# A change to a kernel

A Trainium2 kernel in Tile for eight cores. Each change is traced through the code before it is run; then its result is given, and at the end why.

## The inputs

From the reference program:

~~~python
D_MODEL = 1024
BATCH = 1
SEQ = 512
DEPTH = 2
CHUNK = 128
D_SGU = D_MODEL
SGU_GROUPS = 8
SGU_GC = D_SGU // SGU_GROUPS
D_POOL = D_MODEL
POOL_WINDOWS = (2, 4, 8, 16)
POOL_GROUPS = len(POOL_WINDOWS)
POOL_GC = D_POOL // POOL_GROUPS
D_CONV = D_MODEL
CONV_WIDTH = 31
N_BRANCH = 3
D_FF = -(-8 * D_MODEL // (3 * 256)) * 256
EPS = 1e-6
OFF_U = 0
OFF_V = OFF_U + D_SGU
OFF_POOL = OFF_V + D_SGU
OFF_GLU = OFF_POOL + D_POOL
OFF_GATE = OFF_GLU + 2 * D_CONV
D_IN = OFF_GATE + N_BRANCH * D_MODEL
kernel_name = "hybrid_sgu_pool_conv_adaln_block"
_drawn_inputs = setup_float32
def setup_float32(seed: int = 0) -> dict:
    key = jax.random.key(0)
    ks = jax.random.split(key, 32)
    L, D = DEPTH, D_MODEL
    def nrm(k, shape, scale):
        return jax.random.normal(k, shape, dtype=jnp.float32) * scale
    return {
        "x": nrm(ks[0], (BATCH, SEQ, D), 1.0),
        "c": nrm(ks[1], (BATCH, D), 1.0),
        "w_ada": nrm(ks[2], (L, D, 6 * D), 0.5 * D ** -0.5),
        "b_ada": nrm(ks[3], (L, 6 * D), 0.01),
        "g_mix": 1.0 + nrm(ks[4], (L, D), 0.1),
        "w_in": nrm(ks[5], (L, D, D_IN), D ** -0.5),
        "b_in": nrm(ks[6], (L, D_IN), 0.01),
        "sgu_ln_g": 1.0 + nrm(ks[7], (L, D_SGU), 0.1),
        "sgu_ln_b": nrm(ks[8], (L, D_SGU), 0.01),
        "sgu_w_s": nrm(ks[9], (L, SGU_GROUPS, CHUNK, CHUNK), 0.5 * CHUNK ** -0.5),
        "sgu_b_s": 1.0 + nrm(ks[10], (L, SGU_GROUPS, CHUNK), 0.1),
        "w_pa": nrm(ks[11], (L, D_SGU, D), D_SGU ** -0.5),
        "pool_w": nrm(ks[12], (L, POOL_GROUPS, POOL_GC, POOL_GC), POOL_GC ** -0.5),
        "pool_scale": 1.0 + nrm(ks[13], (L, D_POOL), 0.1),
        "w_pb": nrm(ks[14], (L, D_POOL, D), D_POOL ** -0.5),
        "conv_w": nrm(ks[15], (L, CONV_WIDTH, D_CONV), CONV_WIDTH ** -0.5),
        "conv_b": nrm(ks[16], (L, D_CONV), 0.01),
        "conv_ln_g": 1.0 + nrm(ks[17], (L, D_CONV), 0.1),
        "conv_ln_b": nrm(ks[18], (L, D_CONV), 0.01),
        "w_pc": nrm(ks[19], (L, D_CONV, D), D_CONV ** -0.5),
        "w_out": nrm(ks[20], (L, D, D), D ** -0.5),
        "g_ffn": 1.0 + nrm(ks[21], (L, D), 0.1),
        "w_ffn_in": nrm(ks[22], (L, D, 2 * D_FF), D ** -0.5),
        "w_ffn_out": nrm(ks[23], (L, D_FF, D), D_FF ** -0.5),
        "g_final": 1.0 + nrm(ks[24], (D,), 0.1),
    }
def setup_float32(seed=0):
    import zlib
    import numpy as np
    out = dict(_drawn_inputs(seed))
    spreads = {}
    factors = {'b_ada': 3.554,
     'b_in': 8.0,
     'sgu_ln_g': 8.0,
     'sgu_ln_b': 64.0,
     'sgu_b_s': 3.361,
     'conv_b': 8.0,
     'conv_ln_g': 3.247,
     'conv_ln_b': 42.214,
     'pool_scale': 3.109}
    for name, (base, spread) in spreads.items():
        noise = np.random.default_rng([zlib.crc32(name.encode()), seed]).standard_normal(out[name].shape)
        drawn = base * np.exp(spread * noise) if base else spread * noise
        out[name] = __import__('jax').numpy.asarray(drawn.astype(out[name].dtype))
    for name, factor in factors.items():
        out[name] = (out[name] * factor).astype(out[name].dtype)
    return out
def setup_inputs():
    return {k: jnp.asarray(v).astype(jnp.bfloat16) for k, v in setup_float32(0).items()}
~~~

## The kernel

This version passes the check below. Parts that the changes do not touch are left out, as marked.

~~~python
import numpy as np
import ml_dtypes
import concourse.bass as bass
from concourse import mybir
BF = mybir.dt.bfloat16
F32 = mybir.dt.float32
A = mybir.AluOpType
AF = mybir.ActivationFunctionType
AX = mybir.AxisListType
ALL8 = ("core_a", "core_b", "hbm")
L = 2
D = 1024
S = 512
P = 128
NH = 2
T = S // NH
NC = T // P
KT = 8
FF = 2816
FS = FF // 8
FM = ((0, 128), (128, 128), (256, 96))
EPS = 1e-6
WINS = (2, 4, 8, 16)
PAD = 32
# ... lines 25 to 68 left out
def kernel(tc, ins, outs):
    nc = tc.nc
    ET = mybir.EngineType
# ... lines 72 to 79 left out
    with tc.sbuf_pool(name="sb", bufs=1) as sb, tc.sbuf_pool(name="wk", bufs=2) as wk, \
            tc.psum_pool(name="mm", bufs=5) as mm, tc.psum_pool(name="ax", bufs=3) as ax, \
            tc.manual_schedule():
        def st(shape, dt, name, tag=""):
            return sb.tile(shape, dt, name=name, tag=tag)
        def pmm():
            return mm.tile([P, 512], F32, name="pmm", tag="pmm")
        def pax(dt=F32, n=512):
            return ax.tile([P, n], dt, name="pax", tag="pax")
# ... lines 89 to 104 left out
        Z = st([P, 4, PAD + S + 4], BF, "Z")
# ... lines 106 to 120 left out
        for idx, nm in ((40, "conv_b"), (41, "conv_ln_g"), (42, "conv_ln_b"), (43, "sgu_ln_g")):
            pdma(out=par[idx:idx + 65:64, :], in_=ins[nm])
        def late_params():
            for idx, nm in ((44, "sgu_ln_b"), (45, "g_ffn")):
                pdma(out=par[idx:idx + 65:64, :], in_=ins[nm])
            pdma(out=par[0:16, :], in_=ins["pool_scale"].rearrange("l (b c) -> (l b) c", c=P))
            pdma(out=par[47:48, :], in_=ins["g_final"].unsqueeze(0))
            pdma(out=wsg[:], in_=ins["sgu_w_s"].rearrange("l o t s -> t (l o) s"))
            pdma(out=bsrow[:], in_=ins["sgu_b_s"].rearrange("l o t -> o l t"))
            pdma(out=brep[:], in_=ins["sgu_ln_b"].partition_broadcast(P))
        pid = nc.sync.partition_id()
        ident = cst[:, 0:128]
        ones = cst[:, 128:256]
# ... lines 134 to 146 left out
        DEPTH = 2
        def paced(out_, in_):
            d = nc.sync.dma_start(out=out_, in_=in_)
            if len(chain) >= DEPTH:
                tc.add_manual_dep(d.ins, chain[-DEPTH].ins.name,
                                  mybir.DependencyInfo(mybir.DependencyClass.Sync, mybir.DependencyReason.DATA),
                                  reason="pace the weight loads")
            chain.append(d)
        def drip(n, key):
            for _ in range(n):
                if not queue:
                    return
                mark = len(chain)
                queue.pop(0)()
                for d in chain[mark:]:
                    tc.add_manual_dep(d.ins, ev[key].ins.name,
                                      mybir.DependencyInfo(mybir.DependencyClass.Sync, mybir.DependencyReason.DATA),
                                      reason="load behind an exchange")
        def alloc(l):
            lo = st([P, 4, KT, P], BF, f"w_inl{l}", "early0" if l else "")
            hi = st([P, 4, KT, P], BF, f"w_inh{l}", "early1" if l else "")
            w_in.append([lo[:, b] for b in range(4)] + [hi[:, b] for b in range(4)])
            w_in[l].append(lo)
            w_p.append([st([P, KT, P], BF, f"w_{n}{l}") for n in ("pa", "pb", "pc")])
            w_o.append(st([P, KT, P], BF, f"w_o{l}"))
            pw.append(st([P, 8, 256], BF, f"pw{l}", "pw"))
            w_fi.append(st([P, KT, 2, FS], BF, f"w_fi{l}", "early2" if l else ""))
            w_fo.append(st([P, 3, D], BF, f"w_fo{l}", "early3" if l else ""))
        def load_win(l, b):
            paced(w_in[l][b], win_v[l, :, :, b, bass.ds(pid, 1), :].rearrange("p k r c -> p k (r c)"))
        def load_ada(l, c0, c1):
            for a in range(c0, c1, 2048):
                paced(wada[l][:, a:a + 2048], ins["w_ada"][l][:, a:a + 2048])
        def load_pool(l):
            paced(pw[l][:], ins["pool_w"][l].rearrange("g (m p) c -> p (g m) c", p=P))
            paced(w_p[l][1][:], ins["w_pb"][l].rearrange("(k p) c -> p k c", p=P))
        def load_proj(l):
            paced(w_p[l][0][:], ins["w_pa"][l].rearrange("(p k) c -> p k c", k=KT))
            paced(w_p[l][2][:], ins["w_pc"][l].rearrange("(p k) c -> p k c", k=KT))
        def load_o(l):
            paced(w_o[l][:], ins["w_out"][l].rearrange("(p k) c -> p k c", k=KT))
        def ffn_parts(l):
            def fi(t, k):
                paced(w_fi[l][:, k:k + 4, t, :], wfi_v[l, :, k:k + 4, t, bass.ds(pid, 1), :].rearrange("p k r c -> p k (r c)"))
            return [lambda t=t, k=k: fi(t, k) for t in range(2) for k in (0, 4)] + [
                lambda: paced(w_fo[l][:, 0:2, :], ins["w_ffn_out"][l][0:256, :].rearrange("(k p) d -> p k d", p=P)),
                lambda: paced(w_fo[l][0:96, 2, :], ins["w_ffn_out"][l][256:352, :])]
        alloc(0)
        dma = nc.sync.dma_start
        def first_loads(after):
            dma(out=parb[:], in_=ins["b_in"].rearrange("l (b r c) -> (l b) r c", b=8, r=8)[:, bass.ds(pid, 1), :].rearrange("b r c -> b (r c)"))
            dma(out=par[46:46 + 65:64, :], in_=ins["g_mix"].rearrange("l (r c) -> l r c", c=P)[:, bass.ds(pid, 1), :].rearrange("l r c -> l (r c)"))
            load_win(0, 4)
            tc.add_manual_dep(chain[0].ins, after.ins.name,
# ... lines 201 to 225 left out
        AW = ((0, 16), (16, 48), (48, 96))
# ... lines 227 to 229 left out
        brb = [[st([P, KT, T], BF, f"br{i}{h}") for i in range(3)] for h in range(NH)]
        mgb = [st([P, KT, T], BF, f"mg{h}") for h in range(NH)]
        rsb = [brb[h][0] for h in range(NH)]
        sdb = [brb[h][1] for h in range(NH)]
        vstr = [st([P, 8, 2 * NC], F32, f"vstr{h}") for h in range(NH)]
        cstr = [st([P, 8, 2 * NC], F32, f"cstr{h}") for h in range(NH)]
        xstr = [st([P, 8, NC], F32, f"xstr{h}") for h in range(NH)]
        fin = [brb[h][2][:].rearrange("p r (j c) -> p r j c", c=P) for h in range(NH)]
        shared = ada_r + hbuf + sum(brb, []) + mgb + vstr + cstr + xstr
        flat = [brb[1][i][:].rearrange("p r f -> p (r f)") for i in range(3)]
        quart = [[flat[i][:, 1024 * q:1024 * q + 1024].rearrange("p (r f) -> p r f", f=P) for q in range(2)] for i in range(3)]
        xq = [st([P, 8, 1], F32, f"xq{q}") for q in range(2)]
        shared += xq
        nsem = 3 + NH * (L * 9 + (L - 1) + 1 + 2) + 3
        with tc.collective(replica_groups=[list(range(8))], shared_outs=[t[:] for t in shared], sems=nsem) as cc:
            semi = iter(cc.sems)
            def gather(dst, src, pat, **sizes):
                s = next(semi)
                inc = cc.remote_dma_broadcast_einops(dst, src, remote_sem=s, repeat=pat, sizes=sizes or None)
                cc.wait_inc(s, inc, acquire=[dst])
            def gather2(dst, src):
                gather(dst, src, "R p f -> S p R f")
            def gatherk(dst, src):
                gather(dst, src, "R (a j) f -> S (R a) j f", j=8)
            chalf = st([P, 1], F32, "chalf")
            cact = st([P, 1], BF, "cact")
            nc.scalar.activation(chalf[:], ccol[:], AF.Tanh, scale=0.5)
            ctmp = st([P, 1], F32, "ctmp")
            ada = st([P, 96], F32, "ada")
            def ada_part(i):
                a, b = AW[i]
                ps = pax()
                for g in range(a, b):
                    l, bb = divmod(g, 48)
                    nc.tensor.matmul(ps[:, g - a:g - a + 1], lhsT=wada[l][:, bb * P:(bb + 1) * P], rhs=cact[:], start=True, stop=True)
                cp = nc.vector.tensor_copy(ada_s[i][:], ps[:, 0:b - a])
                gather2(ada_r[i][:], ada_s[i][:])
                return cp
            def ada_sum(i):
                a, b = AW[i]
                t = wk.tile([P, b - a], F32, name="adat", tag="adat")
                nc.vector.tensor_reduce(t[:], ada_r[i][:].rearrange("p r k -> p k r"), AX.X, A.add)
                nc.vector.tensor_tensor(ada[:, a:b], t[:], p2[:, a:b], A.add)
            wst = [st([P, 32, 32], BF, f"wst{l}") for l in range(L)]
            def conv_taps(l):
                pq = pax()
                for i in range(4):
                    for j in range(4):
                        nc.tensor.matmul(pq[32 * i:32 * i + 32, 8 * j:8 * j + 8], lhsT=parc[:, 32 * j:32 * j + 32],
                                         rhs=cst[0:64, 288 + 32 * l + 8 * i:288 + 32 * l + 8 * i + 8], start=True, stop=True, tile_position=(0, 32 * i))
                return pq
            def conv_w(l, pq):
                ws = wk.tile([P, 8, 4], BF, name="ws", tag="ws")
                nc.vector.tensor_copy(ws[:], pq[:, 0:32].rearrange("p (j m) -> p m j", m=8))
                nc.vector.tensor_tensor(wst[l][:], mask32.unsqueeze(1).to_broadcast([P, 32, 32]),
                                        ws[:].rearrange("p m j -> p (m j)").unsqueeze(2).to_broadcast([P, 32, 32]), A.mult)
# ... lines 286 to 291 left out
            jk0 = wk.tile([P, D], BF, name="jk", tag="jk")
            jk1 = wk.tile([P, D], BF, name="jk", tag="jk")
            def x_r(hf):
                sl = slice(2 * hf, 2 * hf + 2)
                nc.vector.tensor_scalar(ms[:, sl], ss[:, sl], 1.0 / D, EPS, A.mult, A.add)
                nc.gpsimd.tensor_tensor(rr[:, sl], ms[:, sl], mhalf[:, 0:2], A.pow)
            def x_norm(hf):
                for k in range(2 * hf, 2 * hf + 2):
                    nc.vector.tensor_scalar(xn[:, k], xt[:, k], rr[:, k:k + 1], None, A.mult)
            def x_tr(hf):
                for q in range(2):
                    pt = mm.tile([P, 4, T], BF, name="pt", tag="pmm")
                    hp[hf, q] = pt
                    for kk in range(4):
                        kt = 4 * q + kk
                        for j in range(NC):
                            nc.tensor.transpose(pt[:, kk, j * P:(j + 1) * P], xn[:, 2 * hf + j, kt * P:(kt + 1) * P], ident)
            nc.scalar.activation(jk0[:], xt[:, 0], AF.Square, accum_out=ss[:, 0:1])
            nc.vector.scalar_tensor_tensor(jk1[:], xt[:, 1], 1.0, xt[:, 1], A.mult, A.mult, accum_out=ss[:, 1:2])
            nc.vector.scalar_tensor_tensor(ctmp[:], chalf[:], 1.0, ccol[:], A.add, A.mult)
            nc.vector.tensor_scalar(cact[:], ctmp[:], 0.5, None, A.mult)
            x_r(0)
            cp = ada_part(0)
            first_loads(cp)
            ppar = pax(BF, 1024)
            nc.tensor.transpose(ppar[:, 0:104], par2[:], ident[0:104, 0:104])
            nc.vector.tensor_copy(p2[:], ppar[:, 0:104])
            x_norm(0)
            x_tr(0)
            nc.scalar.activation(jk0[:], xt[:, 2], AF.Square, accum_out=ss[:, 2:3])
            pqc = conv_taps(0)
            ada_sum(0)
            gm0 = st([P, 8], F32, "gm0")
            nc.vector.scalar_tensor_tensor(gm0[:], ada[:, 8:16], 1.0, p2[:, 96:104], A.add, A.mult)
            def h_first(hf):
                for kk in range(4):
                    for q in range(2):
                        kt = 4 * q + kk
                        src = hp[hf, q][:, kk, :]
                        if q == 1:
                            nc.scalar.activation(hbuf[hf][:, kt], src, AF.Identity, bias=ada[:, kt:kt + 1], scale=gm0[:, kt:kt + 1])
                        else:
                            nc.vector.tensor_scalar(hbuf[hf][:, kt], src, gm0[:, kt:kt + 1], ada[:, kt:kt + 1], A.mult, A.add)
# ... lines 335 to 341 left out
            bi = st([P, L, 8], F32, "bi")
            pb_ = pax(BF, 1024)
            nc.tensor.transpose(pb_[:, 0:16], parb[:], ident[0:16, 0:16])
            nc.vector.tensor_copy(bi[:].rearrange("p l b -> p (l b)"), pb_[:, 0:16])
            nc.vector.tensor_scalar(hb[:].rearrange("p l b -> p (l b)"), pb_[:, 0:16], 0.5, None, A.mult)
# ... lines 347 to 350 left out
            def prm(l, idx, n=1):
                return pc[:, 64 * l + idx:64 * l + idx + n]
            def params():
                pp = pax(BF, 1024)
                nc.tensor.transpose(pp[:, 0:P], par[:], ident)
                nc.vector.tensor_copy(pc[:], pp[:, 0:P])
                for l in range(L):
                    nc.vector.tensor_scalar(clh[:, l], prm(l, 41, 2), 0.5, None, A.mult)
                    nc.vector.tensor_copy(psc[:, l], pp[:, 8 * l:8 * l + 8])
            def residual():
                for hf in range(NH):
                    pt = pax(BF, 1024)
                    for j in range(NC):
                        nc.tensor.transpose(pt[:, j * P:(j + 1) * P], xo[:, 2 * hf + j, :], ident)
                    nc.vector.tensor_copy(xr[hf][:], pt[:, 0:T])
            ow = st([P, 12], F32, "ow")
            gx = st([P, L, 2], F32, "gx")
            hg = st([P, L, 2], F32, "hg")
            def own_cols(a, b):
                t = wk.tile([P, 12, 8], F32, name="asel", tag="asel")
                nc.vector.tensor_tensor(t[:, a:b], ada[:].rearrange("p (a b) -> p a b", b=8)[:, a:b],
                                        onehot.unsqueeze(1).to_broadcast([P, b - a, 8]), A.mult)
                nc.vector.tensor_reduce(ow[:, a:b], t[:, a:b], AX.X, A.add)
            def ada_own(l):
                own_cols(2 if l == 0 else 6, 6 if l == 0 else 12)
                if l:
                    nc.vector.scalar_tensor_tensor(gx[:, l, 0:1], ow[:, 6 * l + 1:6 * l + 2], 1.0, prm(l, 46), A.add, A.mult)
                nc.vector.scalar_tensor_tensor(gx[:, l, 1:2], ow[:, 6 * l + 4:6 * l + 5], 1.0, prm(l, 45), A.add, A.mult)
                nc.vector.tensor_scalar(hg[:, l, 0:1], ow[:, 6 * l + 2:6 * l + 3], 0.5, None, A.mult)
                nc.vector.tensor_scalar(hg[:, l, 1:2], ow[:, 6 * l + 5:6 * l + 6], 0.5, None, A.mult)
# ... lines 381 to 383 left out
            def sgu_wT(l):
                pt = pax(BF, 1024)
                nc.tensor.transpose(pt[:, 0:P], wsg[:, l], ident)
                nc.vector.tensor_tensor(wT[:, l], pt[:, 0:P], triu, A.mult)
            def sgu_br(l):
                pb = pax()
                nc.tensor.matmul(pb[:, 0:P], lhsT=brep[:, l], rhs=wT[:, l], start=True, stop=False)
                nc.tensor.matmul(pb[:, 0:P], lhsT=ones[0:1, :], rhs=bsrow[:, l], start=False, stop=True)
                nc.vector.tensor_copy(br[:, l], pb[:, 0:P])
            def fold_t(l):
                pT = wk.tile([P, 4, 2, 256], BF, name="pT", tag="pT", bufs=1)
                for g in range(4):
                    pt = ax.tile([P, 2, 256], BF, name="pax", tag="pax")
                    for kt in range(2):
                        for mt in range(2):
                            nc.tensor.transpose(pt[:, kt, mt * P:(mt + 1) * P], pw[l][:, 2 * g + mt, kt * P:(kt + 1) * P], ident)
                    nc.vector.tensor_copy(pT[:, g], pt[:])
                wps = wk.tile([P, KT, P], BF, name="wps", tag="jk")
                nc.vector.tensor_tensor(wps[:], w_p[l][1][:], psc[:, l].unsqueeze(2).to_broadcast([P, KT, P]), A.mult)
                return pT, wps
            def fold_m(l, pT, wps):
                wpbf[l] = w_p[l][1]
                for g2 in range(2):
                    pf = pax()
                    for q in range(4):
                        g, mt = divmod(4 * g2 + q, 2)
                        for kt in range(2):
                            nc.tensor.matmul(pf[:, q * P:(q + 1) * P], lhsT=pT[:, g, kt, mt * P:(mt + 1) * P], rhs=wps[:, 2 * g + kt, :], start=(kt == 0), stop=(kt == 1))
                    nc.scalar.copy(wpbf[l][:, 4 * g2:4 * g2 + 4, :], pf[:].rearrange("p (q c) -> p q c", c=P))
# ... lines 413 to 418 left out
            def proj(l, hf, blk):
                ps = pmm()
                for n, kt in enumerate((0, 4, 1, 5, 2, 6, 3, 7)):
                    nc.tensor.matmul(ps[:, 0:T], lhsT=w_in[l][blk][:, kt], rhs=hbuf[hf][:, kt], start=(n == 0), stop=(n == KT - 1))
                return ps
            def s_glu(l, hf):
                ps = proj(l, hf, 4)
                th = wk.tile([P, T], BF, name="th", tag="th")
                nc.scalar.activation(th[:], ps[:, 0:T], AF.Tanh, scale=0.5, bias=hb[:, l, 4:5])
                ps = proj(l, hf, 3)
                asb = wk.tile([P, T], BF, name="asb", tag="asb")
                nc.scalar.activation(asb[:], ps[:, 0:T], AF.Identity, bias=bi[:, l, 3:4])
                return th, asb
            def s_z(hf, th, asb):
                t0 = T * hf
                nc.vector.scalar_tensor_tensor(zt[:, t0:t0 + T], th[:], 1.0, asb[:], A.add, A.mult)
            def s_Z(hf):
                t0 = T * hf
                n = 0
                for j in range(4):
                    for i in range(4):
                        dst = Z[32 * i:32 * i + 32, j, PAD + t0 + i:PAD + t0 + i + T]
                        src = zt[32 * j:32 * j + 32, t0:t0 + T]
                        if n % 4 == 3:
                            nc.scalar.copy(dst, src)
                        else:
                            nc.vector.tensor_copy(dst, src)
                        n += 1
            def s_vp(l, hf, mid=None):
                vst = wk.tile([P, 2 * NC], F32, name="vst", tag="vst")
                for j in range(NC):
                    ck = NC * hf + j
                    ps = pmm()
                    nc.tensor.matmul(ps[:, 0:256], lhsT=ones[0:1, :], rhs=brow[:, l], start=True, stop=False)
                    for kt in range(KT):
                        nc.tensor.matmul(ps[:, 0:256], lhsT=hbuf[hf][:, kt, j * P:(j + 1) * P], rhs=w_in[l][8][:, 1:3, kt, :], start=False, stop=(kt == KT - 1))
                    nc.scalar.activation(vall[:, ck], ps[:, 0:P], AF.Gelu, accum_out=vst[:, 2 * j:2 * j + 1])
                    nc.vector.tensor_copy(pall[:, ck], ps[:, P:256])
                    jv = wk.tile([P, P], BF, name="jv", tag="jv")
                    nc.scalar.activation(jv[:], vall[:, ck], AF.Square, accum_out=vst[:, 2 * j + 1:2 * j + 2])
                    if j == 0 and mid:
                        mid()
                gather2(vstr[hf][:], vst[:])
            def s_conv(l, hf):
                t0 = T * hf
                ps = pmm()
                for m in range(8):
                    c0 = PAD + t0 - 4 * (7 - m)
                    for j in range(4):
                        nc.tensor.matmul(ps[32 * j:32 * j + 32, 0:T], lhsT=wst[l][:, 4 * m + j, :], rhs=Z[:, j, c0:c0 + T],
                                         start=(m == 0), stop=(m == 7), tile_position=(0, 32 * j))
                zs = wk.tile([P, T], BF, name="zs", tag="zs")
                nc.scalar.activation(zc[hf][:], ps[:, 0:T], AF.Identity, bias=prm(l, 40))
                nc.scalar.activation(zs[:], ps[:, 0:T], AF.Square, bias=prm(l, 40))
                return zs
            def s_cstats(l, hf, zs):
                pst = pax()
                for j in range(NC):
                    nc.tensor.matmul(pst[:, 2 * j:2 * j + 1], lhsT=zc[hf][:, j * P:(j + 1) * P], rhs=ones[:, 0:1], start=True, stop=True)
                    nc.tensor.matmul(pst[:, 2 * j + 1:2 * j + 2], lhsT=zs[:, j * P:(j + 1) * P], rhs=ones[:, 0:1], start=True, stop=True)
                cs = wk.tile([P, 2 * NC], F32, name="cs", tag="cs")
                ev["cs"] = nc.vector.tensor_copy(cs[:], pst[:, 0:2 * NC])
                gather2(cstr[hf][:], cs[:])
            def s_pool(l, hf):
                pp = pax()
                for j in range(NC):
                    ck = NC * hf + j
                    nc.tensor.matmul(pp[:, j * P:(j + 1) * P], lhsT=pall[:, ck], rhs=(bfirst if ck == 0 else bmain), start=True, stop=(ck == 0))
                    if ck:
                        nc.tensor.matmul(pp[:, j * P:(j + 1) * P], lhsT=pall[:, ck - 1], rhs=bprev, start=False, stop=True)
                po = wk.tile([P, T], BF, name="po", tag="po")
                nc.scalar.copy(po[:], pp[:, 0:T])
                return po
            def s_u(l, hf):
                ps = proj(l, hf, 0)
                nc.scalar.activation(ub[hf][:], ps[:, 0:T], AF.Gelu, bias=bi[:, l, 0:1])
            def s_gate(l, hf, g):
                ps = proj(l, hf, 5 + g)
                nc.scalar.activation(gt[hf][:, g], ps[:, 0:T], AF.Tanh, scale=0.5, bias=hb[:, l, 5 + g:6 + g])
            def ln_stats(src, nm):
                tot = wk.tile([P, NC, 2], F32, name="tot" + nm, tag="tot" + nm)
                nc.vector.tensor_reduce(tot[:].rearrange("p j k -> p (j k)"), src.rearrange("p r k -> p k r"), AX.X, A.add)
                mu = wk.tile([P, NC], F32, name="mu" + nm, tag="mu" + nm)
                nc.vector.tensor_scalar(mu[:], tot[:, :, 0], 1.0 / D, None, A.mult)
                m2 = wk.tile([P, NC], F32, name="m2" + nm, tag="m2" + nm)
                nc.vector.tensor_tensor(m2[:], mu[:], mu[:], A.mult)
                var = wk.tile([P, NC], F32, name="var" + nm, tag="var" + nm)
                nc.vector.scalar_tensor_tensor(var[:], tot[:, :, 1], 1.0 / D, m2[:], A.mult, A.subtract)
                nc.vector.tensor_scalar(var[:], var[:], 0.0, EPS, A.max, A.add)
                r = wk.tile([P, NC], F32, name="r" + nm, tag="r" + nm)
                nc.gpsimd.tensor_tensor(r[:], var[:], mhalf[:, 0:NC], A.pow)
                return mu, r
            def s_vh(hf, mu, r):
                vh = wk.tile([P, NC, P], BF, name="vh", tag="vh")
                for j in range(NC):
                    nc.vector.tensor_scalar(vh[:, j], vall[:, NC * hf + j], mu[:, j:j + 1], r[:, j:j + 1], A.subtract, A.mult)
                return vh
            def s_sgu(l, hf, vh):
                pm = pax()
                for j in range(NC):
                    nc.tensor.matmul(pm[:, j * P:(j + 1) * P], lhsT=vh[:, j], rhs=wT[:, l], start=True, stop=True)
                t1 = wk.tile([P, NC, P], BF, name="t1", tag="t1")
                nc.vector.scalar_tensor_tensor(t1[:], pm[:, 0:T].rearrange("p (j t) -> p j t", t=P), prm(l, 43),
                                               br[:, l].unsqueeze(1).to_broadcast([P, NC, P]), A.mult, A.add)
                sg = wk.tile([P, T], BF, name="sg", tag="sg")
                ev["sg"] = nc.vector.tensor_tensor(sg[:], t1[:].rearrange("p j t -> p (j t)"), ub[hf][:], A.mult)
                gatherk(brb[hf][0][:], sg[:])
            def bcast(r, nm):
                pb = pax()
                for j in range(NC):
                    dg = wk.tile([P, P], BF, name="dg" + nm, tag="dg" + nm)
                    nc.vector.tensor_scalar(dg[:], ident, r[:, j:j + 1], None, A.mult)
                    nc.tensor.matmul(pb[:, j * P:(j + 1) * P], lhsT=ones, rhs=dg[:], start=True, stop=True)
                return pb
            def s_cbc(mu, r):
                mr = wk.tile([P, NC], F32, name="mr", tag="mr")
                nc.vector.tensor_tensor(mr[:], mu[:], r[:], A.mult)
                pr = bcast(r, "r")
                return pr, bcast(mr, "m")
            def s_silu(l, hf, pr, pm):
                t1 = wk.tile([P, T], F32, name="ct1", tag="f32t", bufs=4)
                nc.vector.tensor_tensor(t1[:], zc[hf][:], pr[:, 0:T], A.mult)
                t2 = wk.tile([P, T], BF, name="ct2", tag="ct2")
                nc.vector.tensor_tensor(t2[:], t1[:], pm[:, 0:T], A.subtract)
                th = wk.tile([P, T], BF, name="cth", tag="cth")
                nc.scalar.activation(th[:], t2[:], AF.Tanh, scale=clh[:, l, 0:1], bias=clh[:, l, 1:2])
                xh = wk.tile([P, T], BF, name="cxh", tag="cxh")
                nc.vector.tensor_scalar(xh[:], t2[:], clh[:, l, 0:1], clh[:, l, 1:2], A.mult, A.add)
                sl = wk.tile([P, T], BF, name="csl", tag="csl")
                ev["sl"] = nc.vector.scalar_tensor_tensor(sl[:], th[:], 1.0, xh[:], A.add, A.mult)
                gatherk(brb[hf][2][:], sl[:])
            def s_y(l, hf, i):
                w = (w_p[l][0], wpbf[l], w_p[l][2])[i]
                ps = pmm()
                for kt in range(KT):
                    nc.tensor.matmul(ps[:, 0:T], lhsT=w[:, kt], rhs=brb[hf][i][:, kt], start=(kt == 0), stop=(kt == KT - 1))
                m = wk.tile([P, T], F32, name=f"ym{i}", tag="ym", bufs=4)
                nc.vector.scalar_tensor_tensor(m[:], gt[hf][:, i], 1.0, ps[:, 0:T], A.add, A.mult)
                return m
            def s_merge(l, hf, m0, m1):
                s1 = wk.tile([P, T], F32, name="ys", tag="ys")
                nc.vector.tensor_tensor(s1[:], m0[:], m1[:], A.add)
                return s1
            def s_mg(l, hf, s1, m2):
                mg = wk.tile([P, T], BF, name="ymg", tag="ymg")
                ev["mg"] = nc.vector.tensor_tensor(mg[:], s1[:], m2[:], A.add)
                gatherk(mgb[hf][:], mg[:])
            def s_out(l, hf):
                ps = pmm()
                for kt in range(KT):
                    nc.tensor.matmul(ps[:, 0:T], lhsT=w_o[l][:, kt], rhs=mgb[hf][:, kt], start=(kt == 0), stop=(kt == KT - 1))
                nc.vector.scalar_tensor_tensor(xr[hf][:], ps[:, 0:T], hg[:, l, 0:1], xr[hf][:], A.mult, A.add)
            def s_sq(hf):
                sq = wk.tile([P, T], BF, name="sq", tag="sq")
                nc.scalar.activation(sq[:], xr[hf][:], AF.Square)
                return sq
            def s_xstats(hf, sq):
                pst = pax()
                for j in range(NC):
                    nc.tensor.matmul(pst[:, j:j + 1], lhsT=sq[:, j * P:(j + 1) * P], rhs=ones[:, 0:1], start=True, stop=True)
                xs = wk.tile([P, NC], F32, name="xs", tag="xs")
                nc.vector.tensor_scalar(xs[:], pst[:, 0:NC], 1.0 / D, EPS / 8, A.mult, A.add)
                gather2(xstr[hf][:], xs[:])
            def rms_r(hf):
                tot = wk.tile([P, NC], F32, name="xtot", tag="xtot")
                nc.vector.tensor_reduce(tot[:], xstr[hf][:].rearrange("p r k -> p k r"), AX.X, A.add)
                r = wk.tile([P, NC], F32, name="xrs", tag="xrs")
                nc.gpsimd.tensor_tensor(r[:], tot[:], mhalf[:, 0:NC], A.pow)
                return r
            def s_norm(hf, r, g, sh):
                s_ho(hf, bcast(r, "x"), g, sh)
            def s_ho(hf, pr, g, sh):
                t1 = wk.tile([P, T], F32, name="xt1", tag="f32t", bufs=4)
                nc.vector.tensor_tensor(t1[:], xr[hf][:], pr[:, 0:T], A.mult)
                ho = wk.tile([P, T], BF, name="ho", tag="ho")
                ev["ho"] = nc.vector.tensor_scalar(ho[:], t1[:], g, sh, A.mult, A.add)
                gather2(hbuf[hf][:], ho[:])
            def s_ffn_in(l, hf, mi, act, mid=None):
                m0, mn = FM[mi]
                pg = pmm()
                for kt in range(KT):
                    nc.tensor.matmul(pg[0:mn, 0:T], lhsT=w_fi[l][:, kt, 0, m0:m0 + mn], rhs=hbuf[hf][:, kt], start=(kt == 0), stop=(kt == KT - 1))
                if mid:
                    mid()
                pu = pmm()
                for kt in range(KT):
                    nc.tensor.matmul(pu[0:mn, 0:T], lhsT=w_fi[l][:, kt, 1, m0:m0 + mn], rhs=hbuf[hf][:, kt], start=(kt == 0), stop=(kt == KT - 1))
                tg = wk.tile([P, T], BF, name="tg", tag="tg")
                nc.scalar.activation(tg[0:mn], pg[0:mn, 0:T], AF.Tanh, scale=0.5)
                s1 = wk.tile([P, T], F32, name="fs1", tag="f32t", bufs=4)
                nc.vector.scalar_tensor_tensor(s1[0:mn], tg[0:mn], 1.0, pg[0:mn, 0:T], A.add, A.mult)
                ev["act"] = nc.vector.tensor_tensor(act[0:mn, mi], s1[0:mn], pu[0:mn, 0:T], A.mult)
            def new_act():
                return wk.tile([P, 3, T], BF, name="act", tag="act")
            def s_ffn_out(l, hf, act):
                tiles = {}
                def part(q, mis):
                    if q not in tiles:
                        tiles[q] = pmm()
                    for dd in range(2):
                        dm = 2 * q + dd
                        for mi in mis:
                            mn = FM[mi][1]
                            nc.tensor.matmul(tiles[q][:, dd * T:(dd + 1) * T], lhsT=w_fo[l][0:mn, mi, dm * P:(dm + 1) * P], rhs=act[0:mn, mi], start=(mi == 0 and dd == 0), stop=(mi == 2 and dd == 1))
                def evac(q):
                    dst = sdb[hf][:, 2 * q:2 * q + 2, :].rearrange("p a t -> p (a t)")
                    if q % 2 == 0:
                        nc.scalar.copy(dst, tiles[q][:])
                    else:
                        ev["a2a"] = nc.vector.tensor_copy(dst, tiles[q][:])
# ... lines 629 to 638 left out
            def s_ffn_out_q(l, act):
                tiles = {}
                def part(q, mis):
                    tq, hb_ = divmod(q, 2)
                    if q not in tiles:
                        tiles[q] = pmm()
                    for dd in range(4):
                        dm = 4 * hb_ + dd
                        for mi in mis:
                            mn = FM[mi][1]
                            nc.tensor.matmul(tiles[q][:, dd * P:(dd + 1) * P], lhsT=w_fo[l][0:mn, mi, dm * P:(dm + 1) * P], rhs=act[0:mn, mi, tq * P:(tq + 1) * P],
                                             start=(mi == 0 and dd == 0), stop=(mi == 2 and dd == 3))
                def evac(q):
                    tq, hb_ = divmod(q, 2)
                    dst = quart[1][tq][:, 4 * hb_:4 * hb_ + 4, :].rearrange("p a t -> p (a t)")
                    if hb_ == 0:
                        nc.scalar.copy(dst, tiles[q][:])
                    else:
                        nc.vector.tensor_copy(dst, tiles[q][:])
                def send(tq):
                    s = next(semi)
                    inc = cc.remote_dma_broadcast_einops(quart[0][tq], quart[1][tq], remote_sem=s, rearrange="R p S f -> S p R f")
                    cc.wait_inc(s, inc, acquire=[quart[0][tq]])
                for q in range(3):
                    part(q, (0, 1))
                for q in range(2):
                    part(q, (2,))
                    evac(q)
                send(0)
                part(2, (2,))
                evac(2)
                part(3, (0, 1, 2))
                evac(3)
                send(1)
            def s_tail(l, tq):
                tsl = slice(tq * P, (tq + 1) * P)
                ps = pmm()
                for r in range(8):
                    nc.tensor.matmul(ps[:, 0:P], lhsT=ident, rhs=quart[0][tq][:, r], start=(r == 0), stop=(r == 7))
                xr1 = xr[1][:, tsl]
                nc.vector.scalar_tensor_tensor(xr1, ps[:, 0:P], hg[:, l, 1:2], xr1, A.mult, A.add)
                sq = wk.tile([P, P], BF, name="tsq", tag="sq")
                nc.scalar.activation(sq[:], xr1, AF.Square)
                xg = wk.tile([P, P], BF, name="txg", tag="xg")
                nc.vector.tensor_scalar(xg[:], xr1, pc[:, 47:48], None, A.mult)
                pt = pax(BF, 1024)
                nc.tensor.transpose(pt[:, 0:P], xg[:], ident)
                pst = pax()
                nc.tensor.matmul(pst[:, 0:1], lhsT=sq[:], rhs=ones[:, 0:1], start=True, stop=True)
                fs = wk.tile([P, P], BF, name="tfs", tag="fs")
                nc.vector.tensor_copy(fs[:], pt[:, 0:P])
                xs = wk.tile([P, 1], F32, name="txs", tag="xs")
                nc.vector.tensor_scalar(xs[:], pst[:, 0:1], 1.0 / D, EPS / 8, A.mult, A.add)
                gather2(xq[tq][:], xs[:])
                gather(quart[2][tq], fs[:], "R p c -> S p R c")
            def s_tail_out(tq):
                tot = wk.tile([P, 1], F32, name="ttot", tag="xtot")
                nc.vector.tensor_reduce(tot[:], xq[tq][:].rearrange("p r k -> p k r"), AX.X, A.add)
                r = wk.tile([P, 1], F32, name="trs", tag="xrs")
                nc.gpsimd.tensor_tensor(r[:], tot[:], mhalf[:, 0:1], A.pow)
                fo = wk.tile([P, D], BF, name="fo", tag="jk")
                nc.vector.tensor_scalar(fo[:].rearrange("p (r c) -> p r c", c=P), quart[2][tq], r[:], None, A.mult)
                ck = 2 + tq
                nc.sync.dma_start(out=out[ck * P:(ck + 1) * P, :], in_=fo[:])
            def s_red(l, hf):
                ps = pmm()
                for r in range(8):
                    nc.tensor.matmul(ps[:, 0:T], lhsT=ident, rhs=rsb[hf][:, r], start=(r == 0), stop=(r == 7))
                nc.vector.scalar_tensor_tensor(xr[hf][:], ps[:, 0:T], hg[:, l, 1:2], xr[hf][:], A.mult, A.add)
            def s_final_send(hf, sq):
                xg = wk.tile([P, T], BF, name="xg", tag="xg")
                nc.vector.tensor_scalar(xg[:], xr[hf][:], pc[:, 47:48], None, A.mult)
                pt = pax(BF, 1024)
                for j in range(NC):
                    nc.tensor.transpose(pt[:, j * P:(j + 1) * P], xg[:, j * P:(j + 1) * P], ident)
                fs = wk.tile([P, NC, P], BF, name="fs", tag="fs")
                nc.vector.tensor_copy(fs[:].rearrange("p j c -> p (j c)"), pt[:, 0:T])
                s_xstats(hf, sq)
                gather(fin[hf], fs[:], "R p j c -> S p R j c")
            def s_final_out(hf, r):
                for j in range(NC):
                    ck = NC * hf + j
                    fo = wk.tile([P, D], BF, name="fo", tag="jk")
                    nc.vector.tensor_scalar(fo[:].rearrange("p (r c) -> p r c", c=P), fin[hf][:, :, j, :], r[:, j:j + 1], None, A.mult)
                    nc.sync.dma_start(out=out[ck * P:(ck + 1) * P, :], in_=fo[:])
            def vnorm(hf):
                return ln_stats(vstr[hf][:], "v")
            def cnorm(hf):
                return ln_stats(cstr[hf][:], "c")
            for l in range(L):
                last = l == L - 1
                ffn = (gx[:, l, 1:2], ow[:, 6 * l + 3:6 * l + 4])
                red = {}
                def red_b():
                    s_red(l - 1, 1)
                    red["sq"] = s_sq(1)
                gn = (gx[:, l, 0:1], ow[:, 6 * l:6 * l + 1])
                th, asb = s_glu(l, 0)
                s_z(0, th, asb)
                s_Z(0)
                s_vp(l, 0, red_b if l else None)
# ... lines 740 to 744 left out
                else:
                    s_xstats(1, red["sq"])
                zs = s_conv(l, 0)
                po = s_pool(l, 0)
                s_u(l, 0)
                if l:
                    r1 = rms_r(1)
                s_cstats(l, 0, zs)
                gather2(brb[0][1][:], po[:])
                vs = vnorm(0)
                s_gate(l, 0, 0)
                if l:
                    nb = bcast(r1, "x")
                    vh = s_vh(0, *vs)
                    s_ho(1, nb, *gn)
                else:
                    vh = s_vh(0, *vs)
                    sgu_br(0)
                s_gate(l, 0, 1)
                s_sgu(l, 0, vh)
                drip(2, "sg")
                cs = cnorm(0)
                s_gate(l, 0, 2)
                if l == 0:
                    fo = fold_t(0)
                th, asb = s_glu(l, 1)
                cb = s_cbc(*cs)
                s_z(1, th, asb)
                s_silu(l, 0, *cb)
                drip(2, "sl")
                s_Z(1)
                s_vp(l, 1)
                if l == 0:
                    fold_m(0, *fo)
                    ada_part(1)
                m0 = s_y(l, 0, 1)
                m1 = s_y(l, 0, 0)
                s1 = s_merge(l, 0, m0, m1)
                m2 = s_y(l, 0, 2)
                s_mg(l, 0, s1, m2)
                if l == 0:
                    drip(1, "mg")
                zs = s_conv(l, 1)
                po = s_pool(l, 1)
                vs = vnorm(1)
                s_u(l, 1)
                s_cstats(l, 1, zs)
                gather2(brb[1][1][:], po[:])
                vh = s_vh(1, *vs)
                s_sgu(l, 1, vh)
                if l == 0:
                    drip(1, "sg")
                    residual()
                    ada_sum(1)
                    ada_own(0)
                cs = cnorm(1)
                s_out(l, 0)
                sq = s_sq(0)
                s_gate(l, 1, 0)
                s_xstats(0, sq)
                s_gate(l, 1, 1)
                cb = s_cbc(*cs)
                r = rms_r(0)
                s_silu(l, 1, *cb)
                if l == 0:
                    drip(1, "sl")
                s_gate(l, 1, 2)
                m0 = s_y(l, 1, 1)
                nb = bcast(r, "x")
                s_ho(0, nb, *ffn)
                drip(1, "ho")
                m1 = s_y(l, 1, 0)
                s1 = s_merge(l, 1, m0, m1)
                m2 = s_y(l, 1, 2)
                s_mg(l, 1, s1, m2)
                drip(1, "mg")
                if not last:
                    sgu_wT(1)
                    pqc = conv_taps(1)
                    conv_w(1, pqc)
                act = new_act()
                s_ffn_in(l, 0, 0, act)
                drip(2, "act")
                if not last:
                    sgu_br(1)
                s_out(l, 1)
                sq = s_sq(1)
                s_ffn_in(l, 0, 1, act, lambda: s_xstats(1, sq))
                r = rms_r(1)
                s_ffn_in(l, 0, 2, act)
                s_norm(1, r, *ffn)
                drip(2, "ho")
                if not last:
                    ada_part(2)
                s_ffn_out(l, 0, act)
                drip(2, "a2a")
                if not last:
                    ada_sum(2)
                    ada_own(1)
                act = new_act()
                def red_a():
                    s_red(l, 0)
                    red["sqa"] = s_sq(0)
                s_ffn_in(l, 1, 0, act)
                drip(3, "act")
                s_ffn_in(l, 1, 1, act, red_a)
                if not last:
                    s_xstats(0, red["sqa"])
                    fo = fold_t(1)
                    r = rms_r(0)
                    s_ffn_in(l, 1, 2, act)
                    s_norm(0, r, gx[:, l + 1, 0:1], ow[:, 6 * l + 6:6 * l + 7])
                    drip(3, "ho")
                    fold_m(1, *fo)
                    s_ffn_out(l, 1, act)
                    drip(2, "a2a")
                else:
                    s_ffn_in(l, 1, 2, act)
                    s_final_send(0, red["sqa"])
                    s_ffn_out_q(l, act)
                    r = rms_r(0)
                    s_final_out(0, r)
                    s_tail(l, 0)
                    s_tail(l, 1)
                    s_tail_out(0)
                    s_tail_out(1)
~~~

## The check

Each version is built for the chip and then run in the instruction-level simulator with its race detector on. The run must end, and the outputs must be finite and agree with the reference within bounds. A version can fail by a data race, a semaphore race, a deadlock, NaN or inf, wrong values, a read of memory that it has not written, or a refusal by the build. The simulator fills memory that was never written with NaN and refuses most reads of bytes that still belong to an earlier tile. Tile gives a tile its slot at its first write; tiles of one tag take their slots in the order in which the code first writes them, while other ready work may be reordered; a deadlock over slots is found when the kernel is built.

## Change 1, to the kernel above

~~~diff
--- before.py
+++ after.py
@@ -523,19 +523,25 @@
                 sg = wk.tile([P, T], BF, name="sg", tag="sg")
                 ev["sg"] = nc.vector.tensor_tensor(sg[:], t1[:].rearrange("p j t -> p (j t)"), ub[hf][:], A.mult)
                 gatherk(brb[hf][0][:], sg[:])
+            def diags(r, nm):
+                dg = wk.tile([P, NC, P], BF, name="dg" + nm, tag="dg", bufs=4)
+                for j in range(NC):
+                    nc.vector.tensor_scalar(dg[:, j], ident, r[:, j:j + 1], None, A.mult)
+                return dg
+            def spread(dg):
+                pb = pax()
+                nc.tensor.matmul(pb[:, 0:T], lhsT=ones, rhs=dg[:].rearrange("p j t -> p (j t)"), start=True, stop=True)
+                return pb
             def bcast(r, nm):
-                pb = pax()
-                for j in range(NC):
-                    dg = wk.tile([P, P], BF, name="dg" + nm, tag="dg" + nm)
-                    nc.vector.tensor_scalar(dg[:], ident, r[:, j:j + 1], None, A.mult)
-                    nc.tensor.matmul(pb[:, j * P:(j + 1) * P], lhsT=ones, rhs=dg[:], start=True, stop=True)
-                return pb
+                return spread(diags(r, nm))
             def s_cbc(mu, r):
                 mr = wk.tile([P, NC], F32, name="mr", tag="mr")
                 nc.vector.tensor_tensor(mr[:], mu[:], r[:], A.mult)
                 pr = bcast(r, "r")
                 return pr, bcast(mr, "m")
             def s_silu(l, hf, pr, pm):
+                s_silu_b(l, hf, *s_silu_a(l, hf, pr, pm))
+            def s_silu_a(l, hf, pr, pm):
                 t1 = wk.tile([P, T], F32, name="ct1", tag="f32t", bufs=4)
                 nc.vector.tensor_tensor(t1[:], zc[hf][:], pr[:, 0:T], A.mult)
                 t2 = wk.tile([P, T], BF, name="ct2", tag="ct2")
@@ -544,6 +550,8 @@
                 nc.scalar.activation(th[:], t2[:], AF.Tanh, scale=clh[:, l, 0:1], bias=clh[:, l, 1:2])
                 xh = wk.tile([P, T], BF, name="cxh", tag="cxh")
                 nc.vector.tensor_scalar(xh[:], t2[:], clh[:, l, 0:1], clh[:, l, 1:2], A.mult, A.add)
+                return th, xh
+            def s_silu_b(l, hf, th, xh):
                 sl = wk.tile([P, T], BF, name="csl", tag="csl")
                 ev["sl"] = nc.vector.scalar_tensor_tensor(sl[:], th[:], 1.0, xh[:], A.add, A.mult)
                 gatherk(brb[hf][2][:], sl[:])
@@ -556,7 +564,7 @@
                 nc.vector.scalar_tensor_tensor(m[:], gt[hf][:, i], 1.0, ps[:, 0:T], A.add, A.mult)
                 return m
             def s_merge(l, hf, m0, m1):
-                s1 = wk.tile([P, T], F32, name="ys", tag="ys")
+                s1 = wk.tile([P, T], F32, name="ys", tag="f32t", bufs=4)
                 nc.vector.tensor_tensor(s1[:], m0[:], m1[:], A.add)
                 return s1
             def s_mg(l, hf, s1, m2):
@@ -670,7 +678,7 @@
                 part(3, (0, 1, 2))
                 evac(3)
                 send(1)
-            def s_tail(l, tq):
+            def s_tail_red(l, tq):
                 tsl = slice(tq * P, (tq + 1) * P)
                 ps = pmm()
                 for r in range(8):
@@ -681,31 +689,34 @@
                 nc.scalar.activation(sq[:], xr1, AF.Square)
                 xg = wk.tile([P, P], BF, name="txg", tag="xg")
                 nc.vector.tensor_scalar(xg[:], xr1, pc[:, 47:48], None, A.mult)
-                pt = pax(BF, 1024)
-                nc.tensor.transpose(pt[:, 0:P], xg[:], ident)
+                return sq, xg
+            def s_tail_send(tq, sq, xg):
                 pst = pax()
                 nc.tensor.matmul(pst[:, 0:1], lhsT=sq[:], rhs=ones[:, 0:1], start=True, stop=True)
-                fs = wk.tile([P, P], BF, name="tfs", tag="fs")
-                nc.vector.tensor_copy(fs[:], pt[:, 0:P])
                 xs = wk.tile([P, 1], F32, name="txs", tag="xs")
                 nc.vector.tensor_scalar(xs[:], pst[:, 0:1], 1.0 / D, EPS / 8, A.mult, A.add)
                 gather2(xq[tq][:], xs[:])
+                pt = pax(BF, 1024)
+                nc.tensor.transpose(pt[:, 0:P], xg[:], ident)
+                fs = wk.tile([P, P], BF, name="tfs", tag="fs")
+                nc.vector.tensor_copy(fs[:], pt[:, 0:P])
                 gather(quart[2][tq], fs[:], "R p c -> S p R c")
             def s_tail_out(tq):
                 tot = wk.tile([P, 1], F32, name="ttot", tag="xtot")
                 nc.vector.tensor_reduce(tot[:], xq[tq][:].rearrange("p r k -> p k r"), AX.X, A.add)
                 r = wk.tile([P, 1], F32, name="trs", tag="xrs")
                 nc.gpsimd.tensor_tensor(r[:], tot[:], mhalf[:, 0:1], A.pow)
-                fo = wk.tile([P, D], BF, name="fo", tag="jk")
-                nc.vector.tensor_scalar(fo[:].rearrange("p (r c) -> p r c", c=P), quart[2][tq], r[:], None, A.mult)
+                fo = mgb[1][:].rearrange("p r f -> p (r f)")[:, D * tq:D * tq + D]
+                nc.vector.tensor_scalar(fo.rearrange("p (r c) -> p r c", c=P), quart[2][tq], r[:], None, A.mult)
                 ck = 2 + tq
-                nc.sync.dma_start(out=out[ck * P:(ck + 1) * P, :], in_=fo[:])
+                nc.sync.dma_start(out=out[ck * P:(ck + 1) * P, :], in_=fo)
             def s_red(l, hf):
                 ps = pmm()
                 for r in range(8):
                     nc.tensor.matmul(ps[:, 0:T], lhsT=ident, rhs=rsb[hf][:, r], start=(r == 0), stop=(r == 7))
                 nc.vector.scalar_tensor_tensor(xr[hf][:], ps[:, 0:T], hg[:, l, 1:2], xr[hf][:], A.mult, A.add)
             def s_final_send(hf, sq):
+                s_xstats(hf, sq)
                 xg = wk.tile([P, T], BF, name="xg", tag="xg")
                 nc.vector.tensor_scalar(xg[:], xr[hf][:], pc[:, 47:48], None, A.mult)
                 pt = pax(BF, 1024)
@@ -713,14 +724,13 @@
                     nc.tensor.transpose(pt[:, j * P:(j + 1) * P], xg[:, j * P:(j + 1) * P], ident)
                 fs = wk.tile([P, NC, P], BF, name="fs", tag="fs")
                 nc.vector.tensor_copy(fs[:].rearrange("p j c -> p (j c)"), pt[:, 0:T])
-                s_xstats(hf, sq)
                 gather(fin[hf], fs[:], "R p j c -> S p R j c")
             def s_final_out(hf, r):
                 for j in range(NC):
                     ck = NC * hf + j
-                    fo = wk.tile([P, D], BF, name="fo", tag="jk")
-                    nc.vector.tensor_scalar(fo[:].rearrange("p (r c) -> p r c", c=P), fin[hf][:, :, j, :], r[:, j:j + 1], None, A.mult)
-                    nc.sync.dma_start(out=out[ck * P:(ck + 1) * P, :], in_=fo[:])
+                    fo = mgb[0][:].rearrange("p r f -> p (r f)")[:, D * j:D * j + D]
+                    nc.scalar.activation(fo.rearrange("p (r c) -> p r c", c=P), fin[hf][:, :, j, :], AF.Copy, scale=r[:, j:j + 1])
+                    nc.sync.dma_start(out=out[ck * P:(ck + 1) * P, :], in_=fo)
             def vnorm(hf):
                 return ln_stats(vstr[hf][:], "v")
             def cnorm(hf):
@@ -770,13 +780,17 @@
                 th, asb = s_glu(l, 1)
                 cb = s_cbc(*cs)
                 s_z(1, th, asb)
+                if l == 0:
+                    ada_part(1)
                 s_silu(l, 0, *cb)
                 drip(2, "sl")
                 s_Z(1)
                 s_vp(l, 1)
                 if l == 0:
                     fold_m(0, *fo)
-                    ada_part(1)
+                    residual()
+                    ada_sum(1)
+                    ada_own(0)
                 m0 = s_y(l, 0, 1)
                 m1 = s_y(l, 0, 0)
                 s1 = s_merge(l, 0, m0, m1)
@@ -794,9 +808,6 @@
                 s_sgu(l, 1, vh)
                 if l == 0:
                     drip(1, "sg")
-                    residual()
-                    ada_sum(1)
-                    ada_own(0)
                 cs = cnorm(1)
                 s_out(l, 0)
                 sq = s_sq(0)
@@ -805,14 +816,14 @@
                 s_gate(l, 1, 1)
                 cb = s_cbc(*cs)
                 r = rms_r(0)
-                s_silu(l, 1, *cb)
-                if l == 0:
-                    drip(1, "sl")
+                sa = s_silu_a(l, 1, *cb)
+                dx = diags(r, "x")
+                s_silu_b(l, 1, *sa)
                 s_gate(l, 1, 2)
+                nb = spread(dx)
+                s_ho(0, nb, *ffn)
                 m0 = s_y(l, 1, 1)
-                nb = bcast(r, "x")
-                s_ho(0, nb, *ffn)
-                drip(1, "ho")
+                drip(2, "ho")
                 m1 = s_y(l, 1, 0)
                 s1 = s_merge(l, 1, m0, m1)
                 m2 = s_y(l, 1, 2)
@@ -861,10 +872,12 @@
                 else:
                     s_ffn_in(l, 1, 2, act)
                     s_final_send(0, red["sqa"])
+                    r = rms_r(0)
                     s_ffn_out_q(l, act)
-                    r = rms_r(0)
                     s_final_out(0, r)
-                    s_tail(l, 0)
-                    s_tail(l, 1)
+                    t0 = s_tail_red(l, 0)
+                    t1 = s_tail_red(l, 1)
+                    s_tail_send(0, *t0)
+                    s_tail_send(1, *t1)
                     s_tail_out(0)
                     s_tail_out(1)
~~~

### Trace

1. Hunks in order.
 - `bcast` splits into `diags` (tag "dg", bufs=4, [P,2,P] BF) and `spread` (one "pax" matmul of 256 columns).
 - `s_silu` splits into `s_silu_a` and `s_silu_b`.
 - "ys" moves into tag "f32t".
 - `s_tail` splits into `s_tail_red` and `s_tail_send`, with the xq gather first.
 - `s_tail_out` stages in `mgb[1]`; `s_final_out` stages in `mgb[0]` on ScalarE.
 - `s_final_send` calls `s_xstats` first.
 - `ada_part(1)` moves before `s_silu(l, 0, ...)`; `residual`, `ada_sum(1)`, `ada_own(0)` move behind `fold_m(0)`.
 - `s_ho(0)` moves before `s_y(l,1,1)`; drips become 0 at "sl" and 2 at "ho".
 - `rms_r(0)` moves before `s_ffn_out_q`.

2. `spread`: is one matmul legal? rhs is `dg[:].rearrange("p j t -> p (j t)")`, contiguous, 256 columns; the output is 256 fp32 = 1024 bytes in one 2 KiB bank, start=True. The columns equal the two former 128-column products. Both halves are written by the j = 0 and j = 1 passes of `diags` before the matmul reads them. Closed.

3. Tag "dg" slots. In `s_cbc` the first two tiles are dgr and dgm, each freed by its own `spread`. Then dx is the third: written after `s_silu_a`, read by `spread(dx)` after `s_gate(l,1,2)`. No other dg tile is written between. Four slots cover three tiles, and a later tile waits only on a TensorE matmul already issued. SBUF: three tags of 2×256 B were 1536 B, now 4×512 = 2048 B; "ys" gave back 2×1024 B. The net shrinks.

4. Tag "f32t" with "ys": could a slot cycle form? Writes in order for a half in layer 0: ct1 (dead at t2), ys (dead at `s_mg`), xt1 (dead at ho), fs1 (dead at act). Between ys's write and `s_mg` only `s_y(...,2)` comes, and it uses "ym". ym holds m0, m1, m2 with bufs=4. No holder waits for a later f32t tile.

5. PSUM "pax" has three slots. In the first moved region `cb` holds pr and pm, then `ada_part(1)` takes `ps = pax()` as the third. Its matmuls and `tensor_copy` depend on wada and cact, not on the release of pr or pm, so they run; `s_silu` then frees the two. Would a fourth be asked for earlier? `s_z`, between, takes none. In the second region pr and pm are read in `s_silu_a` before `nb = spread(dx)` takes a slot, and the `s_xstats` tile is freed by its own scalar op earlier. Closed.

6. The VectorE/TensorE/ScalarE ring at `s_silu_a`, `diags`, `s_silu_b`, `spread`: `s_silu_b` on VectorE waits for th from ScalarE, which needs t2 from earlier on VectorE. `spread(dx)` needs dx, emitted before `s_silu_b`. `r` comes from `rms_r(0)`, whose xstats were sent before `s_cbc`. Every edge points backwards in program order.

7. `gather2(hbuf[0])` is now sent earlier: can a peer still be reading hbuf[0]? The sender needs `r`, which needs xstr[0] from all eight cores. Each peer's `xs` needs xr[0] from `s_out(l,0)`, which needs mgb[0] from all cores. Each `mg` needs gt[0][0..2], sg (vall, ub) and sl (conv after glu) as well as the pool part from `s_vp`. All those are products of that core's `proj(l,0,...)` and `s_vp(l,0)`, the readers of hbuf[0]. So the last old read on every core precedes any new write. Closed by that chain, not by position.

8. `drip(2, "ho")`: ev["ho"] is set in the `s_ho` just above. In layer 0 items popped before `s_ffn_in`: formerly 2+2+1+1+1+1+1 = 9, now 2+2+1+1+0+2+1 = 9. Before `s_out(0,0)` both have 6, so w_o is unaffected. Layer 1 asks for one more at "ho", and `if not queue: return` guards an empty queue. The load behind "ho" waits on work that does not need it.

9. `ada_part(1)`: (16, 48) reads `wada[0][:, 2048:6144]`. Who writes that? `load_ada`, whose call is in left-out lines. Only two queue items instead of four now precede this matmul; if that load were item three or four, the read would come first. The printed lines do not show it. The release of wada for any tile sharing its slot only comes earlier. `ada_r[1]` is used once, so no earlier content can be overwritten.

10. `ada_sum(1)` writes ada[:,16:48] and uses p2, written before layer 0. `ada_own(0)`: `own_cols(2, 6)` needs ada columns 16 to 47, written just before; prm(0,45) reads pc. Is pc written yet? `s_conv(0,0)` already used `prm(l, 40)` earlier, and `params` writes all of pc in one copy, so yes. hg[:,0,0] is first read in `s_out(0,0)`, later still. `residual` reads xo, loaded in left-out lines; the pops before it fall from 6 to 4, another dependence on unseen lines. xr[0] is first read in `s_out(0,0)`.

11. Staging in mgb. The last remote writes are `gatherk(mgb[hf])` of layer 1, whose wait counts all senders before `s_out(1,hf)` reads them. The fo writes follow these reads through tracked tile dependencies, and no gather targets mgb afterwards. Offsets: j or tq 0 covers 0 to 1023, 1 covers 1024 to 2047; KT*T = 2048. The four outputs have four separate regions, so no store is overwritten. The DMA waits on fo's writer.

12. `nc.scalar.activation(fo..., AF.Copy, scale=r[:, j:j+1])`: the input fin is SBUF BF, strided, output contiguous SBUF. The Trainium skill's ScalarE page allows scale as a [128,1] pointer operand and puts copy in every table set. Bias is not given as a tensor. `r` is fp32 from GpSimd, ordered by a semaphore. The value equals the former product.

13. `rms_r(0)` before `s_ffn_out_q`: every core sends xstr[0] in `s_final_send` before its own wait, so no core waits on a peer stuck behind the same wait. "xrs" has two slots: r here lives to `s_final_out`, and `s_tail_out(0)` takes the other; the second tail call reuses r's slot once the ScalarE copies finish.

14. Tail: tsq0/tsq1 in "sq" and txg0/txg1 in "xg" are both alive across the two `s_tail_red` calls; wk has bufs=2, exactly two. The older sqa tile was read by `s_xstats` before, the older xg by its transposes. `s_tail_red(1)` waits for quart[0][1], sent by `send(1)` on every core earlier. In `s_tail_send`, pst then pt take two pax slots, each freed by its copy. xq and quart[2] (brb[1][2]) were last read in `s_y(1,1,2)`, causally before the peers' sends. The semaphore sequence is the same on all cores and the number of gathers is unchanged, so `nsem` still holds.

15. Forecast. No fault follows from the printed lines. The riskiest new access on them is the remote write to hbuf[0], closed by the xstr and mgb chain of step 7. What remains open is the unseen position of the wada and xo loads relative to the moved reads; if one were wrong it would be an unwritten read. A pass is the forecast.

Verdict before the run: it passes the check (chance of passing: 77 in 100).

### Result

The version passed the check.

## Why change 1 passed

A near version was refused by the build:

~~~text
ValueError: Not enough space for pool "wk" with 47.75 kb per partition, max_allocated=0 in MemoryType.SB. There was 42.75 kb per partition left
Pool allocated at kernel.py:89
~~~

From that version to this one:

~~~diff
--- before.py
+++ after.py
@@ -525,5 +525,5 @@
                 gatherk(brb[hf][0][:], sg[:])
             def diags(r, nm):
-                dg = wk.tile([P, NC, P], BF, name="dg" + nm, tag="dg" + nm)
+                dg = wk.tile([P, NC, P], BF, name="dg" + nm, tag="dg", bufs=4)
                 for j in range(NC):
                     nc.vector.tensor_scalar(dg[:, j], ident, r[:, j:j + 1], None, A.mult)
@@ -565,5 +565,5 @@
                 return m
             def s_merge(l, hf, m0, m1):
-                s1 = wk.tile([P, T], F32, name="ys", tag="ys")
+                s1 = wk.tile([P, T], F32, name="ys", tag="f32t", bufs=4)
                 nc.vector.tensor_tensor(s1[:], m0[:], m1[:], A.add)
                 return s1
@@ -707,8 +707,8 @@
                 r = wk.tile([P, 1], F32, name="trs", tag="xrs")
                 nc.gpsimd.tensor_tensor(r[:], tot[:], mhalf[:, 0:1], A.pow)
-                fo = wk.tile([P, D], BF, name="tfo", tag="tfo")
-                nc.vector.tensor_scalar(fo[:].rearrange("p (r c) -> p r c", c=P), quart[2][tq], r[:], None, A.mult)
+                fo = mgb[1][:].rearrange("p r f -> p (r f)")[:, D * tq:D * tq + D]
+                nc.vector.tensor_scalar(fo.rearrange("p (r c) -> p r c", c=P), quart[2][tq], r[:], None, A.mult)
                 ck = 2 + tq
-                nc.sync.dma_start(out=out[ck * P:(ck + 1) * P, :], in_=fo[:])
+                nc.sync.dma_start(out=out[ck * P:(ck + 1) * P, :], in_=fo)
             def s_red(l, hf):
                 ps = pmm()
@@ -729,7 +729,7 @@
                 for j in range(NC):
                     ck = NC * hf + j
-                    fo = wk.tile([P, D], BF, name="fo", tag="jk")
-                    nc.scalar.activation(fo[:].rearrange("p (r c) -> p r c", c=P), fin[hf][:, :, j, :], AF.Copy, scale=r[:, j:j + 1])
-                    nc.sync.dma_start(out=out[ck * P:(ck + 1) * P, :], in_=fo[:])
+                    fo = mgb[0][:].rearrange("p r f -> p (r f)")[:, D * j:D * j + D]
+                    nc.scalar.activation(fo.rearrange("p (r c) -> p r c", c=P), fin[hf][:, :, j, :], AF.Copy, scale=r[:, j:j + 1])
+                    nc.sync.dma_start(out=out[ck * P:(ck + 1) * P, :], in_=fo)
             def vnorm(hf):
                 return ln_stats(vstr[hf][:], "v")
~~~

The tightest place is the space of pool `wk`. The rule comes from the message: the pool must fit in the 42.75 kb per partition left, and the near version asked for 47.75, which is 5 kb too many.

The differing lines account for that:
- "tfo" held 2 slots of 2048 B, 4096 B, and is gone because `fo = mgb[1][:]...[:, D * tq:D * tq + D]` borrows a finished buffer.
- "ys" held 2 × 1024 B, and joins "f32t", which already has `bufs=4`.
- "dgr", "dgm", "dgx" held 3 × 2 × 512 = 3072 B, and become `tag="dg", bufs=4`, 2048 B.

Together 7168 B, 7 kb, leaving 40.75 kb. Without the "tfo" line the other two save only 3 kb, so it is indispensable; it alone saves 4 kb and is not enough. Against the first kernel the new pool is 1536 B smaller.

Borrowing is safe because `s_out` of layer 1 is the last reader of `mgb[hf]`, no later `gatherk` targets it, and the four stored blocks of 128 rows use four separate halves. The early `s_ho(0, nb, *ffn)` is held by its need of `r`, hence of all eight cores' `xstr[0]`, which follow every read of the old `hbuf[0]`.

The trace in hindsight. Step 3 decided the space question: its 1536 to 2048 B and 2×1024 B recount correctly, a net fall of 1536 B. Step 11 closed the borrowed `mgb`. Step 7's chain also holds.

Step 14 is false in "`xq` and `quart[2]` (`brb[1][2]`) were last read in `s_y(1,1,2)`". That is true of `brb[1][2]` only; `xq` has its own tiles, `xq{q}`, written by the tail gathers and read only in `s_tail_out`, so it has no earlier reader.

Steps 9 and 10 rested on left-out lines, the order of the `wada` and `xo` loads. The pass settles both for the simulator: neither moved read met unwritten bytes. Nothing was run on a chip.

To carry over. When a change widens or adds work-pool tiles, add up tag by tag slots times bytes against the passing pool. Where a tile is replaced by a borrowed buffer, check that buffer's last reader and last remote writer.
